# Regrouping the page visits of the strip matmuls that form the modulation vectors

A Trainium2 kernel in Tile, reviewed for correctness before it was run.

## The reference

~~~python
import jax, jax.numpy as jnp
from jax import lax
import numpy as np
D_MODEL = 1024
BATCH = 1
SEQ = 1024
DEPTH = 1
GRID_W = 64
CTX_LEN = 256
N_MIXERS = 2
N_A_LAYERS = (DEPTH + N_MIXERS - 1) // N_MIXERS
N_B_LAYERS = DEPTH // N_MIXERS
POOL_WINDOWS = (2, 4, 8, 16)
POOL_GROUPS = 4
POOL_GROUP_DIM = D_MODEL // POOL_GROUPS
NA_HEADS = 16
NA_HEAD_DIM = D_MODEL // NA_HEADS
WIN_H = 8
WIN_W = 16
COL_BAND = 2 * WIN_W
D_FF = 2816
CONV_W = 3
ADA_CHUNKS = 6
EPS = 1e-6
NEG_INF = -1e30
kernel_name = 'hybrid_pool_natten_dit_block'
def rms_norm(x, g):
    x32 = x.astype(jnp.float32)
    y = x32 * lax.rsqrt(jnp.mean(x32 * x32, axis=-1, keepdims=True) + EPS)
    return (y * g.astype(jnp.float32)).astype(x.dtype)
def modulate(h, shift, scale):
    return h * (1 + scale) + shift
def ada_mods(cond, w, b):
    mods = (jax.nn.silu(cond) @ w + b)[..., None, :]
    return jnp.split(mods, ADA_CHUNKS, axis=-1)
def centred_window_mean(u, w):
    n = u.shape[1]
    u32 = u.astype(jnp.float32)
    cs = jnp.concatenate([jnp.zeros_like(u32[:, :1]), jnp.cumsum(u32, axis=1)], axis=1)
    t = jnp.arange(n)
    lo = jnp.maximum(t - w // 2, 0)
    hi = jnp.minimum(t + w // 2, n)
    cnt = (hi - lo).astype(jnp.float32)
    return ((cs[:, hi] - cs[:, lo]) / cnt[None, :, None]).astype(u.dtype)
def pool_mixer(u, w_groups, scale):
    outs = []
    for g, win in enumerate(POOL_WINDOWS):
        ug = u[..., g * POOL_GROUP_DIM:(g + 1) * POOL_GROUP_DIM]
        outs.append((centred_window_mean(ug, win) - ug) @ w_groups[g])
    return jnp.concatenate(outs, axis=-1) * scale
def depthwise_conv(h, w, b):
    n = h.shape[1]
    p = CONV_W // 2
    hp = jnp.pad(h, ((0, 0), (p, p), (0, 0)))
    out = b
    for j in range(CONV_W):
        out = out + hp[:, j:j + n] * w[j]
    return out
def conv_ffn(u, w_up, conv_w, conv_b, w_down):
    h = depthwise_conv(u @ w_up, conv_w, conv_b)
    gate, val = jnp.split(h, 2, axis=-1)
    return (jax.nn.gelu(gate) * val) @ w_down
def column_band_tables():
    n_cb = GRID_W // WIN_W
    qcol = np.arange(GRID_W).reshape(n_cb, WIN_W)
    band_start = np.clip(np.arange(n_cb) * WIN_W - WIN_W // 2, 0, GRID_W - COL_BAND)
    band = band_start[:, None] + np.arange(COL_BAND)[None]
    win_start = np.clip(qcol - WIN_W // 2, 0, GRID_W - WIN_W)
    kc = band[:, None, :]
    valid = (kc >= win_start[..., None]) & (kc < win_start[..., None] + WIN_W)
    dc = np.clip(kc - qcol[..., None] + WIN_W - 1, 0, 2 * WIN_W - 2)
    return band, valid, dc
def split_heads(t, n_parts):
    bsz, n, _ = t.shape
    t = t.reshape(bsz, n, n_parts, NA_HEADS, NA_HEAD_DIM)
    return [jnp.transpose(t[:, :, j], (0, 2, 1, 3)) for j in range(n_parts)]
def context_self_attention(uc, w_qkv, w_o):
    bsz, m, _ = uc.shape
    q_c, k_c, v_c = split_heads(uc @ w_qkv, 3)
    s = jnp.einsum('bhqd,bhkd->bhqk', q_c, k_c).astype(jnp.float32) * (NA_HEAD_DIM ** -0.5)
    p = jax.nn.softmax(s, axis=-1).astype(v_c.dtype)
    o = jnp.einsum('bhqk,bhkd->bhqd', p, v_c)
    return jnp.transpose(o, (0, 2, 1, 3)).reshape(bsz, m, D_MODEL) @ w_o
def neighbourhood_attention(u, uc, w_qkv, w_o, rpb):
    bsz, n, _ = u.shape
    rows = n // GRID_W
    kh = min(WIN_H, rows)
    n_cb = GRID_W // WIN_W
    nk = kh * COL_BAND
    scale = NA_HEAD_DIM ** -0.5
    band, valid, dc = column_band_tables()
    band_idx = jnp.asarray(band)
    col_valid = jnp.asarray(valid)
    dc_idx = jnp.asarray(dc)
    q, k, v = [t.reshape(bsz, NA_HEADS, rows, GRID_W, NA_HEAD_DIM) for t in split_heads(u @ w_qkv, 3)]
    k_c, v_c = split_heads(uc @ w_qkv[:, D_MODEL:], 2)
    def row_block(r):
        s0 = jnp.clip(r - kh // 2, 0, rows - kh)
        q_r = lax.dynamic_index_in_dim(q, r, axis=2, keepdims=False)
        q_r = q_r.reshape(bsz, NA_HEADS, n_cb, WIN_W, NA_HEAD_DIM)
        def gather_band(t):
            t_r = lax.dynamic_slice_in_dim(t, s0, kh, axis=2)
            t_b = t_r[:, :, :, band_idx]
            return jnp.moveaxis(t_b, 3, 2).reshape(bsz, NA_HEADS, n_cb, nk, NA_HEAD_DIM)
        k_b, v_b = gather_band(k), gather_band(v)
        dr_idx = s0 + jnp.arange(kh) - r + WIN_H - 1
        bias = rpb[:, dr_idx[:, None, None, None], dc_idx[None]]
        bias = jnp.where(col_valid[None, None], bias.astype(jnp.float32), NEG_INF)
        bias = jnp.moveaxis(bias, 1, 3).reshape(NA_HEADS, n_cb, WIN_W, nk)
        s_lat = jnp.einsum('bhnqd,bhnkd->bhnqk', q_r, k_b).astype(jnp.float32) * scale + bias
        s_ctx = jnp.einsum('bhnqd,bhcd->bhnqc', q_r, k_c).astype(jnp.float32) * scale
        p = jax.nn.softmax(jnp.concatenate([s_lat, s_ctx], axis=-1), axis=-1).astype(v.dtype)
        o = (jnp.einsum('bhnqk,bhnkd->bhnqd', p[..., :nk], v_b)
             + jnp.einsum('bhnqc,bhcd->bhnqd', p[..., nk:], v_c))
        return o.reshape(bsz, NA_HEADS, GRID_W, NA_HEAD_DIM)
    o = lax.map(row_block, jnp.arange(rows))
    return jnp.transpose(o, (1, 0, 3, 2, 4)).reshape(bsz, n, D_MODEL) @ w_o
def setup_inputs(seed: int = 0) -> dict:
    key = jax.random.key(seed)
    ks = jax.random.split(key, 19)
    D = D_MODEL
    G = POOL_GROUP_DIM
    def nrm(k, shape, s):
        return jax.random.normal(k, shape, jnp.float32) * s
    return {
        'x': nrm(ks[0], (BATCH, SEQ, D), 1.0),
        'c': nrm(ks[1], (BATCH, D), 1.0),
        'ctx': nrm(ks[2], (BATCH, CTX_LEN, D), 1.0),
        'c_ctx': nrm(ks[3], (D,), 1.0),
        'ada_w': nrm(ks[4], (DEPTH, D, ADA_CHUNKS * D), 0.5 * D ** -0.5),
        'ada_b': nrm(ks[5], (DEPTH, ADA_CHUNKS * D), 0.02),
        'mix_pre_g': 1.0 + nrm(ks[6], (DEPTH, D), 0.05),
        'mix_post_g': 1.0 + nrm(ks[7], (DEPTH, D), 0.05),
        'ffn_pre_g': 1.0 + nrm(ks[8], (DEPTH, D), 0.05),
        'ffn_post_g': 1.0 + nrm(ks[9], (DEPTH, D), 0.05),
        'pool_w': nrm(ks[10], (N_A_LAYERS, POOL_GROUPS, G, G), G ** -0.5),
        'pool_scale': 1.0 + nrm(ks[11], (N_A_LAYERS, D), 0.1),
        'na_w_qkv': nrm(ks[12], (N_B_LAYERS, D, 3 * D), D ** -0.5),
        'na_w_o': nrm(ks[13], (N_B_LAYERS, D, D), D ** -0.5),
        'na_rpb': nrm(ks[14], (N_B_LAYERS, NA_HEADS, 2 * WIN_H - 1, 2 * WIN_W - 1), 0.5),
        'ffn_w_up': nrm(ks[15], (DEPTH, D, 2 * D_FF), D ** -0.5),
        'ffn_conv_w': nrm(ks[16], (DEPTH, CONV_W, 2 * D_FF), CONV_W ** -0.5),
        'ffn_conv_b': nrm(ks[17], (DEPTH, 2 * D_FF), 0.02),
        'ffn_w_down': nrm(ks[18], (DEPTH, D_FF, D), D_FF ** -0.5),
    }
def reference(x, c, ctx, c_ctx, ada_w, ada_b, mix_pre_g, mix_post_g, ffn_pre_g, ffn_post_g,
              pool_w, pool_scale, na_w_qkv, na_w_o, na_rpb,
              ffn_w_up, ffn_conv_w, ffn_conv_b, ffn_w_down):
    for i in range(DEPTH):
        last = i == DEPTH - 1
        j = i // N_MIXERS
        sh1, sc1, g1, sh2, sc2, g2 = ada_mods(c, ada_w[i], ada_b[i])
        csh1, csc1, cg1, csh2, csc2, cg2 = ada_mods(c_ctx, ada_w[i], ada_b[i])
        u = modulate(rms_norm(x, mix_pre_g[i]), sh1, sc1)
        if i % N_MIXERS == 0:
            y = pool_mixer(u, pool_w[j], pool_scale[j])
            if not last:
                uc = modulate(rms_norm(ctx, mix_pre_g[i]), csh1, csc1)
                yc = pool_mixer(uc, pool_w[j], pool_scale[j])
        else:
            uc = modulate(rms_norm(ctx, mix_pre_g[i]), csh1, csc1)
            y = neighbourhood_attention(u, uc, na_w_qkv[j], na_w_o[j], na_rpb[j])
            if not last:
                yc = context_self_attention(uc, na_w_qkv[j], na_w_o[j])
        x = x + g1 * rms_norm(y, mix_post_g[i])
        if not last:
            ctx = ctx + cg1 * rms_norm(yc, mix_post_g[i])
        f = conv_ffn(modulate(rms_norm(x, ffn_pre_g[i]), sh2, sc2),
                     ffn_w_up[i], ffn_conv_w[i], ffn_conv_b[i], ffn_w_down[i])
        x = x + g2 * rms_norm(f, ffn_post_g[i])
        if not last:
            fc = conv_ffn(modulate(rms_norm(ctx, ffn_pre_g[i]), csh2, csc2),
                          ffn_w_up[i], ffn_conv_w[i], ffn_conv_b[i], ffn_w_down[i])
            ctx = ctx + cg2 * rms_norm(fc, ffn_post_g[i])
    return x
_drawn_inputs = setup_inputs
def setup_inputs(seed=0):
    import zlib
    import numpy as np
    out = dict(_drawn_inputs(seed))
    spreads = {}
    factors = {'mix_pre_g': 3.61,
     'mix_post_g': 3.759,
     'ffn_pre_g': 3.001,
     'ffn_post_g': 3.77,
     'ffn_conv_b': 7.456}
    for name, (base, spread) in spreads.items():
        noise = np.random.default_rng([zlib.crc32(name.encode()), seed]).standard_normal(out[name].shape)
        drawn = base * np.exp(spread * noise) if base else spread * noise
        out[name] = __import__('jax').numpy.asarray(drawn.astype(out[name].dtype))
    for name, factor in factors.items():
        out[name] = (out[name] * factor).astype(out[name].dtype)
    return out
~~~

## The kernel before

This version passed the check below.

Parts that the change does not touch are left out, as marked.

~~~python
import heapq
from contextlib import ExitStack
import concourse.bass as bass
import concourse.tile as tile
from concourse import mybir
from concourse.masks import make_identity
from concourse._compat import with_exitstack
F32 = mybir.dt.float32
F32R = mybir.dt.float32r
AF = mybir.ActivationFunctionType
ALU = mybir.AluOpType
PSUM = bass.MemoryType.PSUM
DRAM = bass.MemoryType.DRAM
P = 128
D = 1024
T = 1024
H = 512
NK = D // P
NT = T // P
FF = 2816
NF = FF // P
NH = NF // 2
G = 4
BW = 144
ED = 8
EPS = 1e-6
NPAGE = 50
NBANK = 8
NPLAIN = 1
TUNE = {
    "yorder": (1, 3, 4, 2, 5, 6, 0, 7),
    "spare1": 8,
    "spare2": 8,
    "strips": ("sh1",),
    "LA": 8,
    "OA": 6,
    "x1rank": 1000,
    "dma":
        "x.1 x.0 x.2 x.3 x.4 x.5 x.6 x.7 sc1.0 sc1.1 sc1.2 sc1.3 sc1.4 sc1.5 sc1.6 sc1.7 ab pw.1 pw.0 gr g1.0 "
        "g1row g1.1 g1.2 g1.3 g1.4 g1.5 g1.6 g1.7 a2.0.0.0 a2.1.0.0 a2.0.0.1 a2.1.0.1 a2.0.0.2 a2.1.0.2 "
        "a2.0.0.3 a2.1.0.3 sh1.0 sh1.1 sh1.2 w.0 w.22 sh1.3 sh1.4 sh1.5 sh1.6 sh1.7 cv a2.0.1.0 a2.1.1.0 "
        "a2.0.1.1 a2.1.1.1 a2.0.1.2 a2.1.1.2 a2.0.1.3 a2.1.1.3 w.1 w.23 w.24 w.2 w.3 w.25",
    "early": 0,
    "quarters": ((0, 0), (1, 0), (0, 1), (1, 1)),
}
BIAS = {"y4": 4, "tl0": 6, "a2m0": -2, "a2f0": 2, "g1q": -15, "edge": -30, "pool": -30, "tr01": -8, "z6": 8, "y1": 4, "tr11": -30, "upa0": 15, "conv": 8, "m1": 8}
class Schedule:
    def __init__(self, room):
        self.room = dict(room)
        self.ops, self.kind, self.hist, self.uses = [], {}, {}, {}
        self.cls = ""
    def tile(self, kind, *names):
        for n in names:
            self.kind[n] = kind
    def op(self, eng, fn, r="", w="", after=(), rank=None, spare=0):
        i = len(self.ops)
        eng = [eng] if isinstance(eng[0], str) else list(eng)
        deps, names = set(after), set()
        for keys, wr in ((r, False), (w, True)):
            for k in keys.split():
                n, _, part = k.partition(":")
                names.add(n)
                h = self.hist.setdefault(n, {})
                if part not in h:
                    h[part] = [None, []]
                for q, (lw, rd) in h.items():
                    if q == part or not q or not part:
                        if lw is not None:
                            deps.add(lw)
                        if wr:
                            deps.update(rd)
                if wr:
                    for q in h:
                        if q == part or not part:
                            h[q] = [i, []]
                else:
                    h[part][1].append(i)
        deps.discard(i)
        for n in names:
            self.uses[n] = self.uses.get(n, 0) + 1
        self.ops.append(dict(eng=eng, fn=fn, deps=deps, names=names, rank=rank, spare=spare, bias=BIAS.get(self.cls, 0.0)))
        return i
    def lag(self, a, b):
        return {"D": 0.9}.get(a, 0.2) if a != b else 0.0
    def order(self):
        n = len(self.ops)
        succ = [[] for _ in range(n)]
        for i, o in enumerate(self.ops):
            for d in o["deps"]:
                succ[d].append(i)
        tail = [0.0] * n
        for i in range(n - 1, -1, -1):
            o = self.ops[i]
            e = o["eng"][0][0]
            tail[i] = o["eng"][0][1] + max([tail[s] + self.lag(e, self.ops[s]["eng"][0][0]) for s in succ[i]], default=0.0)
            o["prio"] = tail[i] + o["bias"] if o["rank"] is None else o["rank"]
        left = [len(o["deps"]) for o in self.ops]
        ready_t = [0.0] * n
        free, uses, held = dict(self.room), dict(self.uses), set()
        engines = {e for o in self.ops for e, _ in o["eng"]}
        busy = dict.fromkeys(engines, 0.0)
        cand = {e: set() for e in engines}
        waiting, ends, out = [], [], []
        def open_(i):
            heapq.heappush(waiting, (ready_t[i], i))
        for i in range(n):
            if not left[i]:
                open_(i)
        now, done = 0.0, 0
        while done < n:
            while waiting and waiting[0][0] <= now + 1e-9:
                _, i = heapq.heappop(waiting)
                for e, _ in self.ops[i]["eng"]:
                    cand[e].add(i)
            while ends and ends[0][0] <= now + 1e-9:
                _, i = heapq.heappop(ends)
                done += 1
                for m in self.ops[i]["names"]:
                    uses[m] -= 1
                    if not uses[m] and m in self.kind:
                        free[self.kind[m]] += 1
            moved = True
            while moved:
                moved = False
                for e in sorted(engines):
                    if busy[e] > now + 1e-9 or not cand[e]:
                        continue
                    for i in sorted(cand[e], key=lambda i: (-self.ops[i]["prio"], i)):
                        o = self.ops[i]
                        dur = dict(o["eng"])[e]
                        e0, d0 = o["eng"][0]
                        if e != e0:
                            ahead = sum(self.ops[q]["eng"][0][1] for q in cand[e0]
                                        if self.ops[q]["eng"][0][0] == e0 and self.ops[q]["prio"] > o["prio"])
                            if max(busy[e0], now) + ahead + d0 <= now + dur:
                                continue
                        new = [m for m in o["names"] if m in self.kind and m not in held]
                        need = {}
                        for m in new:
                            need[self.kind[m]] = need.get(self.kind[m], 0) + 1
                        if any(free[k] < c + o["spare"] for k, c in need.items()):
                            continue
                        for k, c in need.items():
                            free[k] -= c
                        held.update(new)
                        for x, _ in o["eng"]:
                            cand[x].discard(i)
                        busy[e] = now + dur
                        heapq.heappush(ends, (now + dur, i))
                        out.append((now, len(out), i, e))
                        for s in succ[i]:
                            ready_t[s] = max(ready_t[s], now + dur + self.lag(e, self.ops[s]["eng"][0][0]))
                            left[s] -= 1
                            if not left[s]:
                                open_(s)
                        moved = True
                        break
            nxt = [t for t in busy.values() if t > now + 1e-9]
            if waiting:
                nxt.append(max(waiting[0][0], now + 1e-6))
            if ends:
                nxt.append(ends[0][0])
            if not nxt and done < n:
                stuck = [(e, len(c)) for e, c in cand.items()]
                raise RuntimeError(f"schedule stuck at {now} {stuck} {free} {done}/{n} {sorted(m for m in held if uses[m])}")
            now = min(nxt, default=now)
        return out
    def run(self, engines):
        for _, _, i, e in self.order():
            self.ops[i]["fn"](engines[e])
@with_exitstack
def pool_ffn_block(ctx, tc, x, c_cols, ada, ada2, ada_bc, ada_br, gains_c, gains_r, pool_w,
                   band, band_e, w_up, conv, w_down, out):
    nc = tc.nc
    V, A, PL, PE = nc.vector, nc.scalar, nc.gpsimd, nc.tensor
    ADD, SUB, MUL = ALU.add, ALU.subtract, ALU.mult
    const = ctx.enter_context(tc.tile_pool(name="const", bufs=1))
    pages = ctx.enter_context(tc.tile_pool(name="pages", bufs=1))
    psum = ctx.enter_context(tc.tile_pool(name="psum", bufs=NBANK, space=PSUM))
    dram = ctx.enter_context(tc.tile_pool(name="dram", bufs=1, space=DRAM))
    ctx.enter_context(tc.manual_schedule())
    S = Schedule({"page": NPAGE, "bank": NBANK})
    op = S.op
    tiles = {}
    def t(name):
        if name not in tiles:
            n = name.replace("~", "_").replace(".", "_")
            if S.kind[name] == "page":
                tiles[name] = pages.tile([P, 1024], F32R if name[-1] == "~" else F32, name=n, tag="page", bufs=NPAGE)
            else:
                tiles[name] = psum.tile([P, H], F32, name=n, tag="ps")
        return tiles[name]
    def lo_(name, h):
        return t(name)[:, h * H:(h + 1) * H]
    def pg(*names):
        S.tile("page", *names)
    def bk(*names):
        S.tile("bank", *names)
    def cst(name, shape):
        return const.tile(shape, F32, name=name, tag=name)
    def copy(e, o, i):
        e.copy(o, i) if e is A else e.tensor_copy(o, i)
    def scale(e, o, i, s):
        if e is A:
            e.activation(o, i, AF.Copy, scale=s)
        elif e is V:
            e.tensor_scalar(o, i, s, None, MUL)
        else:
            e.tensor_scalar(o, i, s, 0.0, MUL, ADD)
    def affine(e, o, i, s, b):
        if e is A:
            e.activation(o, i, AF.Identity, bias=b, scale=s)
        else:
            e.tensor_scalar(o, i, s, b, MUL, ADD)
    def dve(n, k=1):
        return ("V", k * (0.08 + 1.04e-3 * n))
    def dve1(n, k=1):
        return ("V", k * (0.12 + 0.53e-3 * n))
    def act(n, k=1):
        return ("A", k * (0.13 + 0.83e-3 * n))
    def pool(n, k=1):
        return ("P", k * (0.06 + 2.2e-3 * n))
    def pool1(n, k=1):
        return ("P", k * (0.06 + 1.1e-3 * n))
    def pe(us):
        return ("E", us)
    order = [0]
    def load(ap, name, spare=0, fixed=False, part=None, after=(), r="", us=1.32):
        rank = None
        if fixed:
            order[0] += 1
            rank = 1e6 - order[0]
        def fn(e):
            o = t(name) if part is None else lo_(name, part)
            e.dma_start(out=o, in_=ap)
        w = name if part is None else f"{name}:{part}"
        return op(("D", us if part is None else us / 2), fn, r, w, after=after, rank=rank, spare=spare)
    cc, abc, gc = cst("cc", [P, NK]), cst("abc", [P, 4, NK]), cst("gc", [P, 2, NK])
    bnde, cv = cst("bnde", [P, 2, G, ED]), cst("cv", [P, 2 * NF, 4])
    ident, ones = cst("ident", [P, P]), cst("ones", [P, P])
    eps, scx, sel = cst("eps", [P, 1]), cst("scx", [P, NK, 32]), cst("sel", [P, 4])
    sc, th = cst("sc", [P, NK]), cst("th", [P, NK])
    z, zs = cst("z", [P, 2, G, ED]), cst("zs", [P, 2, NK, ED])
    a1, sh1 = cst("a1", [P, NK]), cst("sh1", [P, NK])
    a2 = [cst(f"a2_{h}", [P, 4]) for h in range(2)]
    sh2 = [cst(f"sh2_{h}", [P, 4]) for h in range(2)]
    pg("psr")
    A.dma_start(out=t("psr")[0:1, :], in_=gains_r[0:1])
    nc.sync.dma_start(out=cc, in_=c_cols)
    A.dma_start(out=bnde, in_=band_e)
    V.memset(eps, EPS)
    pg("bnd")
    for g in range(G):
        w, b = 2 << g, t("bnd")[:, g * BW:(g + 1) * BW]
        PL.memset(b, 1.0 / w)
        for base, mult, step, cmp, fill in ((ED + w // 2, 1, -1, ALU.is_ge, 0.0), (w // 2 - 1 - ED, -1, 1, ALU.is_ge, 0.0),
                                            (ED, 1, -1, ALU.not_equal, 1.0 / w - 1.0)):
            PL.affine_select(out=b, in_=b, compare_op=cmp, fill=fill, base=base, pattern=[[step, BW]], channel_multiplier=mult)
    V.memset(ones, 1.0)
    V.memset(sel, 0.0)
    for q in range(4):
        V.memset(sel[32 * q:32 * q + 1, q % 2:q % 2 + 1], 1.0)
        V.memset(sel[32 * q:32 * q + 1, 2 + q // 2:3 + q // 2], 1.0)
    make_identity(nc, ident)
    A.activation(th, cc, AF.Tanh, scale=0.5)
    A.activation(cst("root", [P, 1]), eps, AF.Sqrt)
    V.tensor_scalar(th, th, 0.5, 0.5, MUL, ADD)
    V.tensor_tensor(sc, th, cc, MUL)
    V.tensor_copy(scx, sc[:, :, None].to_broadcast([P, NK, 32]))
    PF = [f for i in range(NPLAIN) for f in (i, NF + i)]
    def wload(f, **kw):
        pg(f"w.{f}")
        load(w_up[f].rearrange("p k f -> p (k f)"), f"w.{f}", **kw)
    def small_load(o, ap, w, us):
        order[0] += 1
        op(("D", us), lambda e: e.dma_start(out=o() if callable(o) else o, in_=ap), "", w, rank=1e6 - order[0])
    pg("g1")
    op(("P", 0.9), lambda e: e.memset(t("g1"), 0.0), "", "g1")
    chunk = {"sc1": 1, "g1": 2, "sh1": 0}
    for item in TUNE["dma"].split():
        n, *k = item.split(".")
        k = [int(v) for v in k]
        sp = dict(fixed=True, spare=TUNE["spare2" if n in ("a2", "w") else "spare1"] if n != "x" else 0)
        if n == "x":
            pg(item)
            load(x[k[0] * P:(k[0] + 1) * P], item, **sp)
        elif n in chunk:
            pg(item)
            load(ada[chunk[n], :, k[0], :], item, **sp)
        elif n == "a2":
            pg(item)
            load(ada2[k[0], k[1], :, k[2]], item, **sp)
        elif n == "w":
            wload(k[0], **sp)
        elif n == "pw":
            pg(item)
            load(pool_w[:, k[0]], item, **sp)
        elif n == "gr":
            pg("grb")
            small_load(lambda: t("grb"), gains_r[1:2].partition_broadcast(P), "grb", 1.4)
        elif n == "g1row":
            small_load(lambda: t("g1")[0:1, :], ada_br[0:1], "g1", 0.1)
        elif n == "ab":
            small_load(abc, ada_bc, "abc", 0.1)
            small_load(gc, gains_c, "gc", 0.1)
        else:
            small_load(cv, conv, "cv", 0.3)
    stat = {}
    def squares(key, srcs, names, junk, bank):
        ms = stat["m" + key] = cst("ms" + key, [P, len(srcs)])
        for i, (src, n) in enumerate(zip(srcs, names)):
            def fn(e, i=i, src=src):
                s = src()
                w = s.shape[-1]
                e.activation(t(junk)[:, i * w:i * w + w], s, AF.Square, scale=1.0 / 32.0, accum_out=ms[:, i:i + 1])
            op(("A", 0.57 if bank else 0.2 + 0.83e-3 * 1024 / len(srcs)), fn, n,
               f"m{key}:{i} {junk}:{i}" if len(srcs) > 1 else f"m{key}:{i} {junk}")
    def rstd(key, n):
        r = stat["r" + key] = cst("rs" + key, [P, 1])
        ms = stat["m" + key]
        def fn(e):
            e.activation(r, ms[:, n - 1:n], AF.Sqrt, bias=ms[:, n - 2:n - 1] if n > 1 else eps)
        for k in range(n - 1):
            op(("A", 0.25), lambda e, k=k: e.activation(ms[:, k:k + 1], ms[:, k:k + 1], AF.Identity,
                                                        bias=ms[:, k - 1:k] if k else eps),
               f"m{key}:{k - 1}" if k else "", f"m{key}:{k}")
        op(("A", 0.25), fn, f"m{key}:{n - 2} m{key}:{n - 1}" if n > 1 else f"m{key}", f"q{key}")
        op(("V", 0.2), lambda e: e.reciprocal(r, r), f"q{key}", f"r{key}")
    def bcast(name, key, dst):
        pg(dst)
        for h in range(2):
            b = f"rb.{key}.{h}"
            bk(b)
            op(pe(1.9), lambda e, b=b, h=h: e.matmul(t(b), ones[0:1, :], t(name)[0:1, h * H:(h + 1) * H], start=True, stop=True),
               name, b, rank=1e6)
            op(("V", 0.6), lambda e, b=b, h=h: e.tensor_copy(lo_(dst, h), t(b)), b, f"{dst}:{h}")
    def macs(key, n, first=True):
        acc = f"{key}" if not first else f"{key}.acc"
        if first:
            pg(acc)
        for k in range(n):
            def fn(e, k=k):
                w = t(f"{key}.{k}")
                s = sc[:, k:k + 1]
                if k == 0 and first:
                    e.tensor_scalar(t(acc), w, s, None, MUL)
                else:
                    e.scalar_tensor_tensor(t(acc), w, s, t(acc), MUL, ADD)
            if k < n - 1 or first:
                op(dve(1024), fn, f"{key}.{k}", acc)
                continue
            for h in range(2):
                op(dve(H), lambda e, k=k, h=h: e.scalar_tensor_tensor(
                    lo_(acc, h), lo_(f"{key}.{k}", h), sc[:, k:k + 1], lo_(acc, h), MUL, ADD), f"{key}.{k}", f"{acc}:{h}")
    def halves(v):
        return v.rearrange("p (h m) -> p h m", h=2)
    def col_sums(key, n, fin, deps, w):
        b = f"cs.{key}"
        bk(b)
        def fn(e):
            for k in range(n):
                e.matmul(t(b)[:, k:k + 1], t(f"{key}.acc")[:, k * P:(k + 1) * P], ones[:, 0:1], start=k == 0, stop=True,
                         skip_group_check=True)
        op(pe(0.22 * n), fn, f"{key}.acc", b)
        op(("V", 0.25), lambda e: fin(halves(t(b)[:, 0:n])), f"{b} {deps}", w)
    def strips(key, pieces):
        b = f"st.{key}"
        bk(b)
        pg(f"{key}.acc")
        for n in range(0, len(pieces), 2):
            def fn(e, n=n):
                for page, parts in pieces[n:n + 2]:
                    for lo, k, q in parts:
                        e.matmul(t(b)[32 * q:32 * q + 32, :], scx[:, k, :], lo_(page, lo), start=n == 0, stop=True,
                                 skip_group_check=True)
            op(pe(0.92), fn, " ".join(page for page, _ in pieces[n:n + 2]), b)
        op(act(H), lambda e: e.copy(lo_(f"{key}.acc", 0), t(b)), b, f"{key}.acc")
    def strip_sums(key, n, fin, deps, w, two=False):
        b = f"cs.{key}"
        bk(b)
        def fn(e):
            for m in range(4):
                e.matmul(t(b)[:, 2 * m:2 * m + 2], t(f"{key}.acc")[:, m * P:(m + 1) * P], sel[:, 2:4] if two else sel[:, 0:2],
                         start=m == 0, stop=True, skip_group_check=True)
        op(pe(0.9), fn, f"{key}.acc", b)
        op(("V", 0.45 if two else 0.25), lambda e: fin(t(b)[:, 0:8].rearrange("p (m h) -> p h m", h=2)), f"{b} {deps}", w)
    S.cls = "pool"
    bcast("psr", "psr", "psrb")
    def bview(j):
        return t(f"band.{j}")[:, 0:G * BW].rearrange("p (g w) -> p g w", g=G)
    for j in range(NT):
        pg(f"band.{j}")
        squares(f"x{j}", [lambda j=j: t(f"x.{j}")], [f"x.{j}"], f"band.{j}", False)
        rstd(f"x{j}", 1)
        def bands(e, j=j):
            r = stat[f"rx{j}"]
            scale(e, t(f"band.{j}")[:, 0:G * BW], t("bnd")[:, 0:G * BW], r)
            if j == 0:
                scale(e, bview(j)[:, :, ED:2 * ED], bnde[:, 0], r)
            if j == NT - 1:
                scale(e, bview(j)[:, :, P:P + ED], bnde[:, 1], r)
        op(("V", 0.45) if 0 < j < NT - 1 else ("V", 0.7), bands, f"rx{j} bnd bnde", f"band.{j}")
    def pool_mm(e, h, g, cx, j, first, last):
        ch = (2 * g + cx) * P
        o = j * P - ED
        lo, hi = max(o, h * H), min(j * P + P + ED, h * H + H)
        e.matmul(t(f"dq.{h}.{g}.{cx}")[:, lo - h * H:hi - h * H], t(f"x.{j}")[:, ch:ch + P],
                 bview(j)[:, g, lo - o:hi - o], start=first, stop=last, skip_group_check=True)
    GC = [(g, cx) for g in range(G) for cx in range(2)]
    for h in range(2):
        for g, cx in GC:
            bk(f"dq.{h}.{g}.{cx}")
        pg(*[f"dt.{h}.{g}" for g in range(G)])
    def evac(h, g, cx):
        op(act(H), lambda e: e.copy(lo_(f"dt.{h}.{g}", cx), t(f"dq.{h}.{g}.{cx}")), f"dq.{h}.{g}.{cx}",
           f"dt.{h}.{g}:{cx}")
    J0 = 1
    for j in (1, 0, 2, 3, 4):
        if j < 4:
            dq0 = op(pe(2.08), lambda e, j=j: [pool_mm(e, 0, g, cx, j, j == J0, g == 0 and j == 3) for g, cx in GC],
                     f"x.{j} band.{j}", " ".join(f"dq.0.{g}.{cx}" for g, cx in GC))
        else:
            for g, cx in GC:
                if g > 0:
                    op(pe(0.26), lambda e, g=g, cx=cx: pool_mm(e, 0, g, cx, 4, False, True), "x.4 band.4", f"dq.0.{g}.{cx}")
                evac(0, g, cx)
    for g, cx in GC:
        def fn(e, g=g, cx=cx):
            for j in range(3, 8):
                pool_mm(e, 1, g, cx, j, j == 3, j == 7)
        op(pe(1.3), fn, " ".join(f"x.{j} band.{j}" for j in range(3, 8)), f"dq.1.{g}.{cx}")
        evac(1, g, cx)
    bk("zq")
    op(pe(0.25), lambda e: e.matmul(t("zq")[:, 0:2 * G * ED], ones, bnde.rearrange("p a g e -> p (a g e)"),
                                    start=True, stop=True), "bnde", "zq", after=[dq0])
    op(act(64), lambda e: e.copy(z.rearrange("p a g e -> p (a g e)"), t("zq")[:, 0:2 * G * ED]), "zq", "z")
    S.cls = "sc1"
    sums = {True: strip_sums, False: col_sums}
    eight = lambda key: [(f"{key}.{k}", [(lo, k, 2 * (k % 2) + lo) for lo in range(2)]) for k in range(NK)]
    if "sc1" in TUNE["strips"]:
        strips("sc1", eight("sc1"))
    else:
        macs("sc1", NK)
    S.cls = "psc"
    for i in range(2):
        def fn(e, i=i):
            v = t(f"pw.{i}").rearrange("p (g k c) -> p g k c", g=2, k=2)
            s = t("psrb").rearrange("p (g c) -> p g c", g=G)[:, 2 * i:2 * i + 2, None, :]
            e.tensor_tensor(v, v, s.to_broadcast([P, 2, 2, 256]), MUL)
        op(dve(1024), fn, "psrb", f"pw.{i}")
    S.cls = "a1"
    def a1_fin(q):
        V.tensor_tensor(halves(a1), q, halves(abc[:, 1, :]), ADD)
        V.scalar_tensor_tensor(a1, a1, 1.0, gc[:, 0, :], ADD, MUL)
    sums["sc1" in TUNE["strips"]]("sc1", NK, a1_fin, "abc gc", "a1")
    S.cls = "wa"
    pg("wa.0", "wa.1")
    for i in range(2):
        for n in range(2):
            def fn(e, i=i, n=n):
                for gk in (2 * n, 2 * n + 1):
                    ss = slice(gk * 256, (gk + 1) * 256)
                    scale(e, t(f"wa.{i}")[:, ss], t(f"pw.{i}")[:, ss], a1[:, 4 * i + gk:4 * i + gk + 1])
            op([dve1(256, 2), act(256, 2)], fn, f"a1 pw.{i}", f"wa.{i}:{n}")
    S.cls = "edge"
    pg("de.0", "de.1")
    def dview(e):
        return t(f"de.{e}").rearrange("p (a b) -> p a b", b=P)
    for e_ in range(2):
        e0 = 0 if e_ == 0 else 384
        for n in range(2):
            def fn(e, s=e_, e0=e0, n=n):
                for g in (2 * n, 2 * n + 1):
                    dv = t(f"dt.{s}.{g}").rearrange("p (a b) -> p a b", b=H)[:, :, e0:e0 + P]
                    e.tensor_tensor(dview(s)[:, 2 * g:2 * g + 2, :], dv,
                                    a1[:, 2 * g:2 * g + 2, None].to_broadcast([P, 2, P]), MUL)
            op(dve(256, 2), fn, f"a1 dt.{e_}.{2 * n} dt.{e_}.{2 * n + 1}", f"de.{e_}:{n}")
    S.cls = "g1"
    bk("g1q.0", "g1q.1")
    macs("g1", NK, first=False)
    for h in range(2):
        op(pe(0.86), lambda e, h=h: e.matmul(t(f"g1q.{h}"), ones, lo_("g1", h), start=True, stop=True), f"g1:{h}",
           f"g1q.{h}")
    S.cls = "g1q"
    for h in range(2):
        op(dve(H), lambda e, h=h: e.tensor_tensor(lo_("grb", h), t(f"g1q.{h}"), lo_("grb", h), MUL),
           f"g1q.{h}", f"grb:{h}")
    S.cls = "sh1"
    if "sh1" in TUNE["strips"]:
        strips("sh1", eight("sh1"))
    else:
        macs("sh1", NK)
    S.cls = "sh1f"
    def sh1_fin(q):
        V.tensor_tensor(halves(sh1), q, halves(abc[:, 0, :]), ADD)
    sums["sh1" in TUNE["strips"]]("sh1", NK, sh1_fin, "abc", "sh1")
    for e_ in range(2):
        def fn(e, s=e_):
            e.tensor_tensor(zs[:, s].rearrange("p (g k) e -> p g k e", k=2),
                            z[:, s, :, None, :].to_broadcast([P, G, 2, ED]),
                            sh1.rearrange("p (g k) -> p g k", k=2)[:, :, :, None].to_broadcast([P, G, 2, ED]), MUL)
            te = dview(s)[:, :, 0:ED] if s == 0 else dview(s)[:, :, P - ED:P]
            e.tensor_tensor(te, te, zs[:, s], ADD)
        op(("V", 0.4), fn, "sh1 z", f"de.{e_}")
    x1d = [dram.tile([P, D], F32, name=f"x1d{j}", tag=f"x1d{j}") for j in range(NT)]
    YO = TUNE['yorder']
    for n, j in enumerate(YO):
        S.cls = f"y{n}"
        pg(f"ty.{j}", f"xn.{j}")
        bk(f"yq.{j}.0", f"yq.{j}.1")
        h, tl = j // 4, (j % 4) * P
        edge = j in (0, NT - 1)
        for b in range(2):
            def fn(e, j=j, h=h, tl=tl, edge=edge, b=b):
                for g in (2 * b, 2 * b + 1):
                    for k in range(2):
                        ct = 2 * g + k
                        ws = slice(((g % 2) * 2 + k) * 256, ((g % 2) * 2 + k + 1) * 256)
                        if edge:
                            lt, rt = dview(h)[:, ct, :], t(f"pw.{b}")[:, ws]
                        else:
                            lt, rt = t(f"dt.{h}.{g}")[:, k * H + tl:k * H + tl + P], t(f"wa.{b}")[:, ws]
                        e.matmul(t(f"yq.{j}.{b}")[:, (g % 2) * 256:(g % 2 + 1) * 256], lt, rt,
                                 start=(k == 0 and g % 2 == 0), stop=(k == 1), skip_group_check=True)
            op(pe(2.0), fn, f"de.{h}:{b} pw.{b}" if edge else f"dt.{h}.{2 * b} dt.{h}.{2 * b + 1} wa.{b}",
               f"yq.{j}.{b}", spare=2)
        squares(f"y{j}", [lambda j=j, b=b: t(f"yq.{j}.{b}") for b in range(2)], [f"yq.{j}.{b}" for b in range(2)],
                f"xn.{j}", True)
        rstd(f"y{j}", 2)
        S.cls = f"m{n}"
        for b in range(2):
            op(dve(H), lambda e, j=j, b=b: e.tensor_tensor(lo_(f"ty.{j}", b), t(f"yq.{j}.{b}"), lo_("grb", b), MUL),
               f"yq.{j}.{b} grb:{b}", f"ty.{j}:{b}")
        op(("V", 1.25), lambda e, j=j: e.scalar_tensor_tensor(t(f"x.{j}"), t(f"ty.{j}"), stat[f"ry{j}"], t(f"x.{j}"), MUL, ADD),
           f"ty.{j} ry{j}", f"x.{j}")
        S.cls = f"z{n}"
        squares(f"z{j}", [lambda j=j: t(f"x.{j}")], [f"x.{j}"], f"xn.{j}", False)
        rstd(f"z{j}", 1)
        op([dve1(1024), act(1024)], lambda e, j=j: scale(e, t(f"xn.{j}"), t(f"x.{j}"), stat[f"rz{j}"]),
           f"x.{j} rz{j}", f"xn.{j}")
        op(("D", 1.46), lambda e, j=j: e.dma_start(out=x1d[j], in_=t(f"x.{j}")), f"x.{j}", f"x1d.{j}", rank=TUNE['x1rank'] + n)
    S.cls = ""
    for h in range(2):
        S.cls = f"a2m{h}"
        strips(f"a2.{h}", [(f"a2.{n}.{h}.{kk}", [(k, 2 * kk + k, 2 * n + k) for k in range(2)])
                           for kk in range(4) for n in range(2)])
        def fin(q, h=h):
            s = slice(4 * h, 4 * h + 4)
            V.tensor_tensor(a2[h], q[:, 0], abc[:, 3, s], ADD)
            V.tensor_tensor(sh2[h], q[:, 1], abc[:, 2, s], ADD)
            V.scalar_tensor_tensor(a2[h], a2[h], 1.0, gc[:, 1, s], ADD, MUL)
        S.cls = f"a2f{h}"
        strip_sums(f"a2.{h}", 4, fin, "abc gc", f"mod.{h}", two=True)
    def split(src, name, after=(), rd=""):
        pg(f"{name}h~", f"{name}l~")
# ... lines 556 to 563 left out
    HALF = ((1, 2, 3, 4), (5, 6, 7, 0))
    for h in range(2):
        for k in range(NK):
# ... lines 567 to 571 left out
            def fn(e, h=h, k=k, q=q):
                for jj in range(4):
                    e.transpose(t(q)[:, jj * P:(jj + 1) * P], t(f"xn.{HALF[h][jj]}")[:, k * P:(k + 1) * P], ident)
            op(pe(0.7), fn, " ".join(f"xn.{j}" for j in HALF[h]), q)
            c, kh = k // 4, k % 2
            S.cls = f"ut{h}{k // 4}"
            mod = lambda e, o, i, k=k, c=c: affine(e, o, i, a2[c][:, k % 4:k % 4 + 1], sh2[c][:, k % 4:k % 4 + 1])
            if c == 0:
                op([("V", 0.72), ("A", 0.66)], lambda e, u=u, kh=kh, q=q, mod=mod: mod(e, lo_(u, kh), t(q)),
# ... lines 581 to 585 left out
    BN = (("11", "12"), ("21", "22"))
# ... lines 587 to 604 left out
    def step(us, fn, r, w, after=()):
        i = op(pe(us), fn, r, w, after=list(after) + chain[-1:])
        chain.append(i)
        return i
# ... lines 609 to 620 left out
    def prod(bank, a, i, b, us=2.72, start=True, stop=True):
# ... lines 622 to 625 left out
        an = f"{a}h~ {a}l~" if i is not None else a
        return step(us, fn, f"{an} " + " ".join(f"B{b}.{c}.h~ B{b}.{c}.l~" for c in range(2)), bank)
    def add_to(o, b, part):
        op(dve(H), lambda e: e.tensor_tensor(lo_(o, part), t(b), lo_(o, part), ADD), b, f"{o}:{part * H}")
# ... lines 630 to 632 left out
    def gates(i):
        return [first[i - 1]] if i - 1 in first and i >= NPLAIN + TUNE["early"] else []
    def pair_head(i):
        rg = f"w.{i}"
# ... lines 637 to 650 left out
    for f in PF:
        bk(f"hq.{f}.0", f"hq.{f}.1")
        pg(f"h.{f}")
    for n, (c, h) in enumerate(TUNE["quarters"]):
        if n == 2:
            for i in range(NPLAIN, NPLAIN + TUNE["early"]):
                pair_head(i)
        S.cls = "main"
# ... lines 659 to 683 left out
    gd = [dram.tile([P, T], F32, name=f"gd{f}", tag=f"gd{f}") for f in range(NF)]
# ... lines 685 to 703 left out
    for i in range(NPLAIN, NF):
        if i >= NPLAIN + TUNE["early"]:
            pair_head(i)
        rg, rv, oa = f"w.{i}", f"w.{NF + i}", gates(i)
# ... lines 708 to 722 left out
        X, Z = f"X.{i}", f"Z.{i}"
# ... lines 724 to 741 left out
        gate(i)
    base = len(chain)
    steps = [(p, f) for p in (1, 5, 6, 3, 7, 4, 2) for f in range(NH)]
    LA, OA = TUNE['LA'], TUNE['OA']
# ... lines 746 to 800 left out
    for s, (p, f) in enumerate(steps):
# ... lines 802 to 812 left out
        if f < NH - 1:
            step(2.72, fn, f"o.{p}.{f}.h~ o.{p}.{f}.l~", " ".join(f"{q}.{m}" for m in range(4)))
            continue
        for m in range(4):
# ... lines 817 to 844 left out
    for h in range(2):
        op(pe(0.86), lambda e, h=h: e.matmul(t(f"g2q.{h}"), ones, lo_("g2", h), start=True, stop=True), f"g2:{h}", f"g2q.{h}")
        op(dve(H), lambda e, h=h: e.tensor_tensor(lo_("gr2", h), t(f"g2q.{h}"), lo_("gr2", h), MUL), f"g2q.{h}", f"gr2:{h}")
    S.cls = ""
# ... lines 849 to 859 left out
    def finish(c, j, spans, bank=None):
        pg(f"jk.{j}")
        key = f"o{j}"
        ms = stat["m" + key] = cst("ms" + key, [P, len(spans)])
        def src(lo, hi):
            return t(bank)[:, 0:hi - lo] if bank and (lo, hi) == spans[-1] else cols(c, lo, hi)
        for i, (lo, hi) in enumerate(spans):
            op(("A", 0.2 + 0.83e-3 * (hi - lo)), lambda e, i=i, lo=lo, hi=hi: e.activation(
                cols(f"jk.{j}", lo, hi), src(lo, hi), AF.Square, scale=1.0 / 32.0, accum_out=ms[:, i:i + 1]),
               bank if bank and i == len(spans) - 1 else f"{c}:{lo}", f"m{key}:{i} jk.{j}:{lo}")
        rstd(key, len(spans))
        for lo, hi in spans:
            op(dve(hi - lo), lambda e, lo=lo, hi=hi: e.tensor_tensor(cols(c, lo, hi), src(lo, hi), cols("gr2", lo, hi), MUL),
               f"gr2:{lo // H}" + (f" {bank}" if bank and (lo, hi) == spans[-1] else ""), f"{c}:{lo}")
        outs = [(H, T)] + [s for s in spans if s[1] <= H]
        for lo, hi in outs:
            ks = " ".join(f"{c}:{q}" for q, r in spans if lo <= q < hi)
            op(dve(hi - lo, 1.1), lambda e, lo=lo, hi=hi: e.scalar_tensor_tensor(cols(c, lo, hi), cols(c, lo, hi), stat[f"r{key}"],
                                                                           cols(f"x1.{j}", lo, hi), MUL, ADD),
# ... lines 879 to 888 left out
    last.remove((0, *end))
    last.insert(len(last) - 2 * NH + 2, (0, *end))
    for f, m, (lo, hi) in last:
        b = f"yb.{m}.{lo}"
# ... lines 893 to 928 left out
def kernel(**inputs):
# ... lines 930 to 958 left out
    args = [nc.dram_tensor(k, v.shape, mybir.dt.from_np(v.dtype), kind="ExternalInput").ap()
            for k, v in arrays.items()]
    args.append(nc.dram_tensor("out_x", (T, D), F32, kind="ExternalOutput").ap())
# ... lines 962 to 966 left out
~~~

## The change

The strip matmuls that multiply the conditioning vector with the modulation weights took two weight pages per scheduled operation. A new table, `TUNE["visit"]`, now sets how many pages each operation takes for each key, so that PE visits these banks fewer times and the list scheduler places longer, better-timed pieces of work. The modelled cost follows the group size, `pe(0.46 * m)`. The accumulation, the evacuation copy and the column sums stay as they were.

~~~diff
--- before.py
+++ after.py
@@ -39,8 +39,9 @@
         "x.1 x.0 x.2 x.3 x.4 x.5 x.6 x.7 sc1.0 sc1.1 sc1.2 sc1.3 sc1.4 sc1.5 sc1.6 sc1.7 ab pw.1 pw.0 gr g1.0 "
         "g1row g1.1 g1.2 g1.3 g1.4 g1.5 g1.6 g1.7 a2.0.0.0 a2.1.0.0 a2.0.0.1 a2.1.0.1 a2.0.0.2 a2.1.0.2 "
         "a2.0.0.3 a2.1.0.3 sh1.0 sh1.1 sh1.2 w.0 w.22 sh1.3 sh1.4 sh1.5 sh1.6 sh1.7 cv a2.0.1.0 a2.1.1.0 "
         "a2.0.1.1 a2.1.1.1 a2.0.1.2 a2.1.1.2 a2.0.1.3 a2.1.1.3 w.1 w.23 w.24 w.2 w.3 w.25",
+    "visit": {"sc1": (2, 2, 2, 2), "a2.0": (4, 4), "a2.1": (2, 2, 4), "sh1": (6, 2)},
     "early": 0,
     "quarters": ((0, 0), (1, 0), (0, 1), (1, 1)),
 }
 BIAS = {"y4": 4, "tl0": 6, "a2m0": -2, "a2f0": 2, "g1q": -15, "edge": -30, "pool": -30, "tr01": -8, "z6": 8, "y1": 4, "tr11": -30, "upa0": 15, "conv": 8, "m1": 8}
@@ -366,15 +367,17 @@
     def strips(key, pieces):
         b = f"st.{key}"
         bk(b)
         pg(f"{key}.acc")
-        for n in range(0, len(pieces), 2):
-            def fn(e, n=n):
-                for page, parts in pieces[n:n + 2]:
+        n = 0
+        for m in TUNE["visit"][key]:
+            def fn(e, n=n, m=m):
+                for page, parts in pieces[n:n + m]:
                     for lo, k, q in parts:
                         e.matmul(t(b)[32 * q:32 * q + 32, :], scx[:, k, :], lo_(page, lo), start=n == 0, stop=True,
                                  skip_group_check=True)
-            op(pe(0.92), fn, " ".join(page for page, _ in pieces[n:n + 2]), b)
+            op(pe(0.46 * m), fn, " ".join(page for page, _ in pieces[n:n + m]), b)
+            n += m
         op(act(H), lambda e: e.copy(lo_(f"{key}.acc", 0), t(b)), b, f"{key}.acc")
     def strip_sums(key, n, fin, deps, w, two=False):
         b = f"cs.{key}"
         bk(b)
~~~

## The check

The check is the build for the chip, then a run in the instruction-level simulator with its race detector on. The run must end, and the outputs must be finite and agree with the reference within bounds. The ways it can end:

A. it passes
B. a data race: two accesses to the same memory (SBUF, PSUM or DRAM) that nothing orders, a PSUM bank conflict among them
C. a semaphore race: a wait that different increments can meet, or an increment or clear that is not ordered with a wait and can change what the wait sees
D. deadlock or hang: instructions wait on each other for ever, whether the build finds the cycle, the simulator stops, or the run times out
E. NaN or inf turns up in an output or on the way
F. wrong values: finite, but they differ from the reference by more than the check allows
G. a read of memory that was never written or still holds another tile's data, or an access out of bounds
H. the build refuses the kernel: no space, an operand or instruction that the hardware rules do not allow, or a check of the builder such as low-precision accumulation
I. the chip stops the program with an error

## The review, before the run

**Coverage of the pieces.** Every tuple in `visit` sums to 8: (2,2,2,2), (4,4), (2,2,4), (6,2). `eight(key)` has 8 pages and the `a2` lists have 4 × 2 = 8. `n += m` walks them without gap or overlap, and `fn` binds `n` and `m` as defaults. `sc1` is not in `TUNE["strips"]`, so it goes through `macs` and its entry is unused.

**Ordering.** Each op lists all its pages as reads and the bank as a write, so the loads, earlier groups and the copy to `.acc` stay ordered. No race is visible.

**Pages and banks.** `sh1` now holds 6 pages before its first visit where it held 2, and `a2.0` holds 4. My rough count while `sh1` loads is x 8, dt 8, pw/wa/de 6, g1/grb 2, w 2, sh1 6 plus accumulators, about 35 of 50. Loads with spare 8 need 9 free. Interior y tiles do not need `sh1`, and they release x and dt pages, so a stuck schedule is unlikely. Each strip key still takes one bank.

**Accumulation flags: least trusted.** The flag is still `start=n == 0`, where `n` is the first piece index of the group. Every matmul in the first group therefore starts an accumulation. The Trainium skill's PSUM page says a `first_mm` matmul clears the written bits of its bank in the quadrants it writes, then overwrites. So only the first matmul into each quadrant may carry it.

With two pages per group this held. For `a2.0`, page `a2.0.0.0` writes quadrants 0 and 1, and `a2.1.0.0` writes 2 and 3. Each quadrant was started once, and later groups added.

With `"a2.0": (4, 4)` the first group is `a2.0.0.0`, `a2.1.0.0`, `a2.0.0.1`, `a2.1.0.1`. The last two write quadrants 0–3 again, still with `start=True`. They overwrite the sums of `kk = 0`, which are contraction chunks 0 and 1. The second group adds `kk = 2, 3`. The result holds chunks 2..7 only, 6 of 8.

With `"sh1": (6, 2)` quadrants 0 and 1 are started by k = 0, 2, 4, and quadrants 2 and 3 by k = 1, 3, 5. Only k = 4..7 survive, half of the sum. `"a2.1": (2, 2, 4)` starts with two pages and stays right.

`skip_group_check=True` and `stop=True` on every matmul leave no group check to object. All values are finite and all bytes were written.

**Does it reach the output?** `sh1` enters only through `zs = z * sh1`. `z` holds the column sums of the edge band, which should be mean weights minus identity. A constant shift cancels in mean minus self, so `z` is near zero and that loss is probably masked.

`a2.0` is not masked. `fin` builds `a2[0]` and `sh2[0]` from it, the FFN scale and shift of channels 0..511, and `affine` applies them to every token. The weights have spread 0.5/√1024 and silu(c) has rms about 0.6, so each full modulation entry is about 0.3. Losing a quarter of the terms leaves an rms error near 0.15 in both scale and shift. `ffn_pre_g` is about 3, so the FFN input is off by about 0.45 against 3 in half the channels, roughly 10 % overall. After the post norm with gain 3.77 and gate near 0.3, the error is around 0.1 against an output of order 2. That is several percent, far above fp32 rounding.

**Numerics, shapes.** Slices, `scx`, `sel` and `strip_sums` are unchanged and match the layout.

A right version would set start per quadrant, for example only for pieces with index below 2.

Chances: A 4 %, B 1 %, C 1 %, D 4 %, E 1 %, F 86 %, G 1 %, H 2 %, I 0 %.

Forecast: F

## The result

The version gave wrong values.

~~~text
output 0 (1, 1024, 1024): relative error 7.627e-02 (under 2e-2 is asked for); farthest at (0, 147, 256): -1.2442985773086548 for -3.244856357574463
~~~

## The repair

A later version passed the same check. Against the failing version:

~~~diff
--- before.py
+++ after.py
@@ -365,21 +365,21 @@
         op(pe(0.22 * n), fn, f"{key}.acc", b)
         op(("V", 0.25), lambda e: fin(halves(t(b)[:, 0:n])), f"{b} {deps}", w)
     def strips(key, pieces):
         b = f"st.{key}"
         bk(b)
         pg(f"{key}.acc")
         n = 0
         for m in TUNE["visit"][key]:
             def fn(e, n=n, m=m):
-                for page, parts in pieces[n:n + m]:
+                for i, (page, parts) in enumerate(pieces[n:n + m]):
                     for lo, k, q in parts:
-                        e.matmul(t(b)[32 * q:32 * q + 32, :], scx[:, k, :], lo_(page, lo), start=n == 0, stop=True,
+                        e.matmul(t(b)[32 * q:32 * q + 32, :], scx[:, k, :], lo_(page, lo), start=n + i < 2, stop=True,
                                  skip_group_check=True)
             op(pe(0.46 * m), fn, " ".join(page for page, _ in pieces[n:n + m]), b)
             n += m
         op(act(H), lambda e: e.copy(lo_(f"{key}.acc", 0), t(b)), b, f"{key}.acc")
     def strip_sums(key, n, fin, deps, w, two=False):
         b = f"cs.{key}"
         bk(b)
         def fn(e):
             for m in range(4):
~~~

## Why

**The fault.** `strips` gives every matmul of a group the flag `start=n == 0`, where `n` is the index of the group's first piece. The flag therefore means "this matmul is in the first group". What a sum needs is "this is the first matmul into its quadrant of the bank". The two agree only while no quadrant is written twice within the first group.

By the Trainium skill's page "PSUM — Partial Sum Buffer", a starting matmul clears the written bits of its bank in the quadrants it writes, and then overwrites.

**Before the change.** A group was always two pieces, `pieces[n:n + 2]`. Piece 0 writes quadrants 0 and 1, and piece 1 writes 2 and 3. This holds for `eight(key)`, where q is `2 * (k % 2) + lo`, and for `a2`, where q is `2 * n + k`. Each quadrant was started exactly once, and that version passed.

**After the change, `"a2.0": (4, 4)`.** The first trip has `n = 0`, `m = 4` and takes `a2.0.0.0`, `a2.1.0.0`, `a2.0.0.1`, `a2.1.0.1`.
- The first two pieces start quadrants 0–3 with contraction chunks 0 and 1.
- The next two start the same quadrants again with chunks 2 and 3, so chunks 0 and 1 are overwritten.
- The second trip has `n = 4` and adds chunks 4 to 7.

The bank ends with 6 of 8 chunks. `fin` builds `a2[0]` and `sh2[0]` from it, the scale and shift of FFN input channels 0–511. They are applied to every token, so the result is finite but wrong: relative error 7.627e-02 where under 2e-2 is asked for.

**`"sh1": (6, 2)`** has the same fault. Quadrants 0 and 1 are started by k = 0, 2, 4, and quadrants 2 and 3 by k = 1, 3, 5. Only chunks 4 to 7 survive. In the code as printed, `sh1` reaches the result only through `zs`, which is added to `ED` = 8 columns at each end of the sequence. The worst element is at token 147, far outside those columns and outside the one-token reach of the convolution. `sh1` cannot have caused that error, but `a2.0` can.

**Not affected.** `"a2.1": (2, 2, 4)` begins with two pieces and stays right. `sc1` is not in `TUNE["strips"]` and goes through `macs`.

**The repair.** `for i, (page, parts) in enumerate(pieces[n:n + m]):` supplies the position within the group, and `start=n + i < 2` makes the flag depend on the piece's place in the whole list. Only pieces 0 and 1 start, one for each pair of quadrants, and every later piece accumulates, whatever the grouping. This cures the sum rather than hiding it. Both changed lines are needed, and the diff has no others. The `visit` table, the `pe(0.46 * m)` cost and `n += m` stay as they were, so the regrouping itself was sound.

**Not settled.** No run separates the `a2.0` loss from the `sh1` loss. How much the `sh1` loss adds at the two ends of the sequence is not shown. In the reference a constant shift cancels in mean minus self, so it should add little.

## On a chip

Yes, the same loss would occur on the chip. The skill's PSUM page says that a starting matmul clears the written bits in its quadrants of the bank and overwrites the elements it writes, here all 512 columns of its quadrant, so the earlier sum is lost. It also says that starting a bank again wrongly raises no error, so only a comparison with a reference shows it. No chip run is shown.

## The review in hindsight

The review was right in both cause and letter. The deciding step was to read `start=n == 0` as a property of the group, and then to list which quadrants the four pieces of `a2.0` write. That gave the count "chunks 2..7 only, 6 of 8". It also followed the loss to the output and estimated "several percent", which fits the measured 7.6 %. The condition it proposed, "pieces with index below 2", is what the repair uses.

One argument was weaker than it could have been. The review set `sh1` aside with "that loss is probably masked", because `z` should be near zero. The code gives a firmer bound: `te` covers only `0:ED` and `P - ED:P` of the edge tiles. Whatever `z` holds, the loss enters at only 16 tokens.

## What to carry to other kernels

When a change regroups a loop that accumulates in PSUM, work out again which matmul is the first into each bank and quadrant. For a sum that later groups add to, a start flag tied to the group or trip number is wrong when a quadrant is written twice in the first group, and also when a quadrant is first written in a later group. Check that the flag follows from which matmul is issued first into each bank and quadrant over the whole sum, and not from the grouping. List the surviving terms for each setting of the table, since one key may stay right while another loses part of its sum.
